# A change to a kernel

A Trainium2 kernel in raw Bass for eight cores. Each change is traced through the code before it is run; then its result is given, and at the end why.

## The inputs

From the reference program:

~~~python
D_MODEL = 1024
BATCH = 1
SEQ = 1024
DEPTH = 2
CHUNK = 64
N_A_LAYERS = DEPTH // 2
N_B_LAYERS = DEPTH - N_A_LAYERS
POOL_WINDOWS = (2, 4, 8, 16)
N_POOL_GROUPS = len(POOL_WINDOWS)
POOL_GROUP_DIM = D_MODEL // N_POOL_GROUPS
HEAD_DIM = 64
N_HEADS = D_MODEL // HEAD_DIM
N_KV_HEADS = 4
GROUP = N_HEADS // N_KV_HEADS
WINDOW = 128
WINDOW_CHUNKS = WINDOW // CHUNK
BAND = WINDOW_CHUNKS * CHUNK
N_BUCKETS = 32
MAX_DISTANCE = 128
D_FF = 4 * D_MODEL
EPS = 1e-6
NEG_INF = -1e30
kernel_name = "yoco_pool_swa_sink_hybrid"
_drawn_inputs = setup_inputs
def setup_inputs(seed: int = 0) -> dict:
    key = jax.random.key(seed)
    ks = jax.random.split(key, 17)
    f32 = jnp.float32
    nrm = lambda k, shp, sc: jax.random.normal(k, shp, f32) * sc
    qd = N_HEADS * HEAD_DIM
    kvd = 2 * N_KV_HEADS * HEAD_DIM
    return {
        "x": nrm(ks[0], (BATCH, SEQ, D_MODEL), 1.0),
        "norm_mix_g": 1.0 + nrm(ks[1], (DEPTH, D_MODEL), 0.02),
        "norm_mlp_g": 1.0 + nrm(ks[2], (DEPTH, D_MODEL), 0.02),
        "pool_w": nrm(ks[3], (N_A_LAYERS, N_POOL_GROUPS, POOL_GROUP_DIM, POOL_GROUP_DIM), POOL_GROUP_DIM ** -0.5),
        "pool_scale": 1.0 + nrm(ks[4], (N_A_LAYERS, D_MODEL), 0.02),
        "norm_kv_g": 1.0 + nrm(ks[5], (D_MODEL,), 0.02),
        "w_kv": nrm(ks[6], (D_MODEL, kvd), D_MODEL ** -0.5),
        "b_kv": nrm(ks[7], (kvd,), 0.02),
        "w_q": nrm(ks[8], (N_B_LAYERS, D_MODEL, qd), D_MODEL ** -0.5),
        "b_q": nrm(ks[9], (N_B_LAYERS, qd), 0.02),
        "sinks": nrm(ks[10], (N_B_LAYERS, N_HEADS), 1.0),
        "rel_bias": nrm(ks[11], (N_BUCKETS, N_HEADS), 0.5),
        "w_o": nrm(ks[12], (N_B_LAYERS, qd, D_MODEL), qd ** -0.5),
        "b_o": nrm(ks[13], (N_B_LAYERS, D_MODEL), 0.02),
        "w_up": nrm(ks[14], (DEPTH, D_MODEL, D_FF), D_MODEL ** -0.5),
        "w_down": nrm(ks[15], (DEPTH, D_FF, D_MODEL), D_FF ** -0.5),
        "norm_f_g": 1.0 + nrm(ks[16], (D_MODEL,), 0.02),
    }
def setup_inputs(seed=0):
    import zlib
    import numpy as np
    out = dict(_drawn_inputs(seed))
    spreads = {}
    factors = {'norm_mix_g': 3.763,
     'pool_scale': 3.856,
     'norm_kv_g': 26.237,
     'b_kv': 116.383,
     'b_q': 8.0,
     'sinks': 64.0,
     'b_o': 112.192,
     'norm_f_g': 23.167,
     'norm_mlp_g': 5.879,
     'rel_bias': 3.649}
    for name, (base, spread) in spreads.items():
        noise = np.random.default_rng([zlib.crc32(name.encode()), seed]).standard_normal(out[name].shape)
        drawn = base * np.exp(spread * noise) if base else spread * noise
        out[name] = __import__('jax').numpy.asarray(drawn.astype(out[name].dtype))
    for name, factor in factors.items():
        out[name] = (out[name] * factor).astype(out[name].dtype)
    return out
~~~

## The kernel

This version passes the check below. Parts that the changes do not touch are left out, as marked.

~~~python
from contextlib import ExitStack
import concourse.bass as bass
import numpy as np
from concourse import mybir
F32 = mybir.dt.float32
F32R = mybir.dt.float32r
ALU = mybir.AluOpType
ACT = mybir.ActivationFunctionType
AX = mybir.AxisListType
P = 128
CORES = 8
SEQ, D, D_FF = 1024, 1024, 4096
DC = D // P
FC = D_FF // P
CHUNK, HEAD_DIM, N_HEADS, N_KV, GROUP = 64, 64, 16, 4, 4
BAND = 2 * CHUNK
KV_D = N_KV * HEAD_DIM
WINDOWS = (2, 4, 8, 16)
GROUP_DIM = D // len(WINDOWS)
N_BUCKETS, MAX_DISTANCE = 32, 128
N_DIAG = 192
EPS = 1e-6
NEG_INF = -1e30
TOK = SEQ // CORES
HALO = CHUNK
L0 = HALO + TOK
LOOK = max(WINDOWS)
OUT_T = L0 // 2
IN_T = OUT_T + LOOK
HB = 512
PIECE = 1024
RAW = 10
SPLIT = 9
UP0 = 0
DOWN0 = UP0 + FC
K0 = DOWN0 + FC
Q0 = K0 + 1
K1 = Q0 + DC // 2
Q1 = K1 + 1
V = Q1 + DC // 2
O = V + 2
UP1 = O + DC
DOWN1 = UP1 + FC
PIECES = DOWN1 + FC
LAST = (slice(0, HB), slice(HB, HB + HB // 2), slice(HB + HB // 2, D))
FINAL = (slice(0, 640), slice(640, D))
WARM_UP, WARM_N = 2, 384
G_MIX0, G_MLP0, G_KV, G_MIX1, G_MLP1, POOL_SCALE = (DC * i for i in range(6))
SINK = 6 * DC
B_K = SINK + N_HEADS // 2
B_Q = B_K + 2
B_O = B_Q + DC
MASK = B_O + DC
N_COLS = MASK + 1
def split_behind(pair):
    def first(i):
        return UP0 + 2 * i + min(SPLIT, SPLIT - 4 + i // 3)
    return range(first(pair), first(pair + 1))
def t5_diagonals():
    n = 127 - np.arange(N_DIAG - 1)
    half = N_BUCKETS // 2
    ret = (n < 0).astype(np.int32) * half
    n = np.abs(n)
    max_exact = half // 2
    large = max_exact + (np.log(np.maximum(n, 1) / max_exact)
                         / np.log(MAX_DISTANCE / max_exact) * (half - max_exact)).astype(np.int32)
    ret = ret + np.where(n < max_exact, n, np.minimum(large, half - 1))
    one_hot = np.zeros((N_BUCKETS, N_DIAG), np.float32)
    one_hot[ret, np.arange(N_DIAG - 1)] = 1.0
    return one_hot
def pool_bands(core):
    bands = np.zeros((IN_T, 2, len(WINDOWS), OUT_T), np.float32)
    i, o = np.arange(IN_T)[:, None], np.arange(OUT_T)[None, :]
    lag = o + LOOK - i
    for tile in range(2):
        pos = TOK * core - HALO + OUT_T * tile + o
        for g, w in enumerate(WINDOWS):
            count = np.where(pos >= 0, np.minimum(pos + 1, w), w).astype(np.float32)
            bands[:, tile, g] = ((lag >= 0) & (lag < w)) / count - (lag == 0)
    return bands
def trunk(nc, x_tok, bands_in_ap, cols_in, pool_w_in, weights, b_v, norm_f_g, rel_bias,
          one_hot_in, ident_in, out):
    ctx = ExitStack()
    with ctx:
        def sb(name, shape, dt=F32):
            return ctx.enter_context(nc.sbuf_tensor(name, shape, dt))
        def sem(name):
            return ctx.enter_context(nc.semaphore(name))
        raw = sb("raw", [P, RAW, PIECE])
        split = sb("split", [P, SPLIT, 2, PIECE], F32R)
        hT = sb("hT", [P, DC, L0])
        h = sb("h", [P, D])
        acts = sb("acts", [P, DC, 2 * L0], F32R)
        q_acts = sb("q_acts", [P, DC, 2 * TOK], F32R)
        tmp_a, tmp_s = sb("tmp_a", [P, 2, HB]), sb("tmp_s", [P, 2, HB])
        squares = sb("squares", [P, 2, L0])
        square_sum = sb("square_sum", [P, L0])
        inv_var0 = sb("inv_var0", [P, L0])
        var1, rstd1 = sb("var1", [P, 2]), sb("rstd1", [P, 2])
        neg_half = sb("neg_half", [P, 2])
        bias = sb("bias", [P, N_HEADS // 2, BAND])
        cols = sb("cols", [P, N_COLS])
        zeros = acts[:, :, :].rearrange("p c n -> p (c n)")[:, 0:WARM_N].bitcast(F32)
        ident, mean_ones = sb("ident", [P, P]), sb("mean_ones", [P, P])
        x_sumsq, x_var, x_rstd = sb("x_sumsq", [P, 2]), sb("x_var", [P, 2]), sb("x_rstd", [P, 2])
        mean3, inv_var3 = sb("mean3", [P, 2]), sb("inv_var3", [P, 2])
        mean4, var4, rstd4 = sb("mean4", [P, 3]), sb("var4", [P, 1]), sb("rstd4", [P, 1])
        neg_max, denom, inv_denom = (sb(n, [P, 4, 4]) for n in ("neg_max", "denom", "inv_denom"))
        with ExitStack() as pooling:
            def sb_pool(name, shape, dt=F32):
                return pooling.enter_context(nc.sbuf_tensor(name, shape, dt))
            sb_pool("behind", [P, FC // 3, 2 * L0])
            x = sb_pool("x", [IN_T, 2, D])
            pool_w = sb_pool("pool_w", [P, 2 * len(WINDOWS), GROUP_DIM])
            bands = sb_pool("bands", [IN_T, 2, len(WINDOWS) * OUT_T])
            bands_r = sb_pool("bands_r", [IN_T, 2, len(WINDOWS) * OUT_T])
            diff = sb_pool("diff", [P, DC, L0])
            one_hot = sb_pool("one_hot", [N_BUCKETS, N_DIAG])
            rel = sb_pool("rel", [N_BUCKETS, N_HEADS])
            diag = sb_pool("diag", [N_HEADS, N_DIAG])
        with ExitStack() as attention:
            def sb_attn(name, shape, dt=F32):
                return attention.enter_context(nc.sbuf_tensor(name, shape, dt))
            kT = sb_attn("kT", [P, 2, L0])
            v = sb_attn("v", [P, 2, KV_D])
# ... lines 126 to 128 left out
            probsT = sb_attn("probsT", [P, 2, 4 * P])
            o_acts = sb_attn("o_acts", [P, DC, 2 * TOK], F32R)
        with ExitStack() as layer1:
            def sb_layer1(name, shape, dt=F32):
                return layer1.enter_context(nc.sbuf_tensor(name, shape, dt))
            sq1 = sb_layer1("sq1", [P, FC, 2 * TOK], F32R)
            gf_row, bv_row = sb_layer1("gf_row", [P, D]), sb_layer1("bv_row", [P, KV_D])
            bias_first = sb_layer1("bias_first", [P, N_HEADS // 2, CHUNK])
        sq0 = sb("sq0", [P, FC, 2 * L0], F32R)
        acts1 = acts[:, :, :].rearrange("p c n -> p (c n)")[:, 0:DC * 2 * TOK].rearrange(
            "p (c n) -> p c n", n=2 * TOK)
        gained = tmp_s[:, :, :].rearrange("p a b -> p (a b)")
        x_squares = tmp_s[:, :, :].rearrange("p a b -> p (a b)")
        h3_squares = bias[:, :, :].rearrange("p (a h) b -> p a (h b)", a=2)
        banks = ctx.enter_context(nc.psum_tensor("banks", [P, 8, HB], F32))
        bank = [banks[:, i, :] for i in range(8)]
        DIAG = bank[1]
        X_T = 4
        DIFF = 0
        MEAN0, MEAN1, RSTD1 = bank[0], bank[0], bank[0]
        KEYS = 4
        Q_OUT = (bank[6], bank[7])
        H_T, VALUES = 0, 2
        Q_T = (bank[1], bank[6])
        PROBS_T = bank[6]
        PV = (bank[7], bank[3], bank[4], bank[5])
        O_OUT = 2
        H3_T = 4
        DOWN_OUT = (banks[:, 2, :], banks[:, 3, 0:HB // 2], banks[:, 7, 0:HB // 2])
        def pool_bank(c):
            return (4 + c) % 8
        def up0_banks(pair):
            return (4, 6, 2)[pair % 3]
        def down0_bank(d):
            return d % 4
        def score_banks(a):
            return (4, 0)[a % 2]
        def up1_bank(b):
            return 4 + (b - 1) % 3 if b else 0
        def sqT_bank(b):
            return 1 - b % 2
        diag_dram = nc.dram_tensor("diag_dram", [N_HEADS, CHUNK, N_DIAG], F32, kind="Internal").ap()
        x_in = [sem(f"x_in{t}") for t in range(2)]
        bands_in = [sem(f"bands_in{t}") for t in range(2)]
        cols_in_sem, pool_w_in_sem, xT_full, xT_copied = (
            sem(n) for n in ("cols_in", "pool_w_in", "xT_full", "xT_copied"))
        rel_in, ident_in_sem, bv_in, gf_in = (sem(n) for n in ("rel_in", "ident_in", "bv_in", "gf_in"))
        raw_in = [sem(f"raw_in{i}") for i in range(RAW // 2)]
        w_hi, w_lo = sem("w_hi"), sem("w_lo")
        multiplied = sem("multiplied")
        zeros_set, consts_set, x_squared, x_var_done, x_rstd_done = (
            sem(n) for n in ("zeros_set", "consts_set", "x_squared", "x_var_done", "x_rstd_done"))
        bands_scaled, diff_full, diff_act, diff_dve = (
            sem(n) for n in ("bands_scaled", "diff_full", "diff_act", "diff_dve"))
        pool_full, h1_done, a_hi, a_lo = (sem(n) for n in ("pool_full", "h1_done", "a_hi", "a_lo"))
        h1_squared, h1_summed, mean0_full, var0_done = (
            sem(n) for n in ("h1_squared", "h1_summed", "mean0_full", "var0_done"))
        diag_full, diag_copied, diag_out, bias_in = (
            sem(n) for n in ("diag_full", "diag_copied", "diag_out", "bias_in"))
        up_copied, up_summed, up_squared, up_hi, up_lo = (
            sem(n) for n in ("up_copied", "up_summed", "up_squared", "up_hi", "up_lo"))
        down_copied, down_summed, h2_done, kvq_hi, kvq_lo = (
            sem(n) for n in ("down_copied", "down_summed", "h2_done", "kvq_hi", "kvq_lo"))
        h2_squared, h2_summed, h2_biased, mean1_full, var1_done, rstd1_done, rstd1_full = (
            sem(n) for n in ("h2_squared", "h2_summed", "h2_biased", "mean1_full", "var1_done", "rstd1_done",
                             "rstd1_full"))
        k_copied, k_summed, k_scaled, k_out, v_full, v_out = (
            sem(n) for n in ("k_copied", "k_summed", "k_scaled", "k_out", "v_full", "v_out"))
        q_out = [sem(f"q_out{half}") for half in range(2)]
        hT_full, h2_out, qT_full, qT_out = (sem(n) for n in ("hT_full", "h2_out", "qT_full", "qT_out"))
        sinks_set, scores_full, logits_done, exp_done, probs_done = (
            sem(n) for n in ("sinks_set", "scores_full", "logits_done", "exp_done", "probs_done"))
        pT_full, pT_copied, pv_full, o_hi, o_lo = (
            sem(n) for n in ("pT_full", "pT_copied", "pv_full", "o_hi", "o_lo"))
        o_full, h3_done, h3_squared, h3T_full, h3_hi, h3_lo = (
            sem(n) for n in ("o_full", "h3_done", "h3_squared", "h3T_full", "h3_hi", "h3_lo"))
        relu_done, sq_done, sqT_full, sq_hi, sq_lo = (
            sem(n) for n in ("relu_done", "sq_done", "sqT_full", "sq_hi", "sq_lo"))
        down_full, h4_done, h4_squared, h4_gained, mean4_summed, var4_done, rstd4_done = (
            sem(n) for n in ("down_full", "h4_done", "h4_squared", "h4_gained", "mean4_summed", "var4_done",
                             "rstd4_done"))
        final_done = [sem(f"final_done{e}") for e in range(len(FINAL))]
        out_done = sem("out_done")
        dve_step = sem("dve_step")
        block = ctx.enter_context(nc.Block())
        @block.sync
        def _(sp):
            sp.dma_start(x[:, 0, :], x_tok[0]).then_inc(x_in[0], 16)
            sp.dma_start(ident[:, :], ident_in).then_inc(ident_in_sem, 16)
            sp.dma_start(x[:, 1, :], x_tok[1]).then_inc(x_in[1], 16)
            for t in range(2):
                sp.dma_start(bands[:, t, :], bands_in_ap[t]).then_inc(bands_in[t], 16)
            sp.dma_start(cols[:, :], cols_in).then_inc(cols_in_sem, 16)
            sp.dma_start(pool_w[:, :, :], pool_w_in).then_inc(pool_w_in_sem, 16)
            for j in range(PIECES // 2):
                slot = j % (RAW // 2)
                if 2 * j >= RAW:
                    sp.wait_ge(w_lo, 2 * j + 2 - RAW)
                sp.dma_start(raw[:, 2 * slot:2 * slot + 2, :], weights[j].rearrange(
                    "p (e n) -> p e n", e=2)).then_inc(raw_in[slot], 16)
            for e in (1, 0):
                sp.wait_ge(final_done[e], 1)
                sp.dma_start(out[:, FINAL[e]], h[:, FINAL[e]]).then_inc(out_done, 16)
            sp.wait_ge(out_done, len(FINAL) * 16)
        @block.gpsimd
        def _(pool):
            pool.dma_start(rel[:, :], rel_bias).then_inc(rel_in, 16)
            pool.dma_start(one_hot[:, :], one_hot_in).then_inc(rel_in, 16)
            pool.memset(neg_half[:, :], -0.5)
            pool.memset(mean_ones[:, :], 1.0 / D).then_inc(consts_set, 1)
            pool.wait_ge(consts_set, 1)
            for t in range(2):
                pool.wait_ge(x_squared, t + 1)
                pool.tensor_scalar(x_var[0:IN_T, t:t + 1], x_sumsq[0:IN_T, t:t + 1], 1.0 / D, EPS, ALU.mult,
                                   ALU.add).then_inc(x_var_done, 1)
                pool.wait_ge(x_var_done, t + 1)
                pool.tensor_tensor(x_rstd[0:IN_T, t:t + 1], x_var[0:IN_T, t:t + 1], neg_half[0:IN_T, 0:1],
                                   ALU.pow).then_inc(x_rstd_done, 1)
            pool.wait_ge(diag_copied, 1)
            pool.dma_start(diag_dram, diag[:, :].rearrange("h (a n) -> h a n", a=1).to_broadcast(
                [N_HEADS, CHUNK, N_DIAG])).then_inc(diag_out, 16)
            pool.wait_ge(diag_out, 16)
            for r in range(2):
                skewed = bass.AP(diag_dram.tensor, r * CHUNK * N_DIAG + CHUNK - 1,
                                 [[N_DIAG - 1, CHUNK], [2 * CHUNK * N_DIAG, N_HEADS // 2], [1, BAND]])
                pool.dma_start(bias[CHUNK * r:CHUNK * r + CHUNK, :, :], skewed).then_inc(bias_in, 16)
            pool.wait_ge(multiplied, K0)
            for a in range(4):
                pairs = 4 * (a // 2)
                pool.tensor_copy(probs[:, a, :, BAND], cols[:, SINK + pairs:SINK + pairs + 4]).then_inc(
                    sinks_set, 1)
            pool.dma_start(bv_row[:, :], b_v.partition_broadcast(P)).then_inc(bv_in, 16)
            pool.dma_start(gf_row[:, :], norm_f_g.partition_broadcast(P)).then_inc(gf_in, 16)
            pool.wait_ge(var1_done, 1)
            pool.tensor_tensor(rstd1[:, :], var1[:, :], neg_half[:, :], ALU.pow).then_inc(rstd1_done, 1)
            pool.wait_ge(var4_done, 1)
            pool.tensor_tensor(rstd4[:, :], var4[:, :], neg_half[:, 0:1], ALU.pow).then_inc(rstd4_done, 1)
        @block.scalar
        def _(act):
            def gain(first, c):
                return cols[:, first + c:first + c + 1]
            def split_hi(p):
                if p >= PIECES:
                    return
                if p >= SPLIT:
                    act.wait_ge(multiplied, p - SPLIT + 1)
                j = p // 2
                act.wait_ge(raw_in[j % (RAW // 2)], 16 * (j // (RAW // 2) + 1))
                act.activation(split[:, p % SPLIT, 0, :], raw[:, p % RAW, :], ACT.Copy).then_inc(w_hi, 1)
            for t in range(2):
                act.wait_ge(x_in[t], 16)
                if t:
                    act.wait_ge(x_squared, t)
                act.activation(x_squares[0:IN_T, :], x[:, t, :], ACT.Square,
                               accum_out=x_sumsq[0:IN_T, t:t + 1]).then_inc(x_squared, 1)
            for i in range(4):
                t, k = i // 2, i % 2
                act.wait_ge(xT_full, i + 1)
                x_half = bank[X_T + i][:, 0:4 * IN_T].rearrange("p (c n) -> p c n", n=IN_T)
                act.activation(hT[:, 4 * k:4 * k + 4, t * OUT_T:(t + 1) * OUT_T], x_half[:, :, LOOK:IN_T],
                               ACT.Copy).then_inc(xT_copied, 1)
            act.wait_ge(cols_in_sem, 16)
            for c in (0, 1, 4, 5):
                act.wait_ge(diff_full, 2 * (c // 2) + 2)
                act.activation(diff[:, c, :], banks[:, DIFF + c // 2, (c % 2) * L0:(c % 2 + 1) * L0], ACT.Copy,
                               scale=gain(G_MIX0, c)).then_inc(diff_act, 1)
# ... lines 295 to 301 left out
            def square_h1(c):
                if c >= 2:
                    act.wait_ge(h1_summed, c - 1)
                act.activation(squares[:, c % 2, :], hT[:, c, :], ACT.Square).then_inc(h1_squared, 1)
            for pair in range(FC // 2):
                f = 2 * pair
                b = up0_banks(pair)
                act.wait_ge(multiplied, UP0 + f + 2)
                if pair >= 2:
                    act.wait_ge(up_squared, pair - 1)
                act.activation(tmp_a[:, pair % 2, 0:2 * L0].rearrange("p (a n) -> p a n", a=2),
                               banks[:, b:b + 2, L0:2 * L0], ACT.Copy).then_inc(up_copied, 1)
                early, *late = split_behind(pair)
# ... lines 315 to 327 left out
            def copy_down0(d):
                act.wait_ge(multiplied, DOWN0 + 4 * d + 4)
                if d == 0:
                    act.wait_ge(up_lo, FC // 2)
                if d >= 2:
                    act.wait_ge(h2_done, d - 1)
                act.activation(tmp_a[:, d % 2, 0:L0], bank[down0_bank(d)][:, L0:2 * L0],
                               ACT.Copy).then_inc(down_copied, 1)
            def kvq_high(d):
                act.wait_ge(h2_done, d + 1)
                act.activation(acts[:, d, 0:L0], hT[:, d, :], ACT.Copy, scale=gain(G_KV, d))
                act.activation(q_acts[:, d, 0:TOK], hT[:, d, HALO:L0], ACT.Copy,
                               scale=gain(G_MIX1, d)).then_inc(kvq_hi, 1)
                if d >= 2:
                    act.wait_ge(h2_summed, d - 1)
                act.activation(squares[:, d % 2, :], hT[:, d, :], ACT.Square).then_inc(h2_squared, 1)
            def add_output_bias(d):
                act.wait_ge(kvq_lo, d + 1)
                act.wait_ge(h2_squared, d + 1)
                act.activation(hT[:, d, HALO:L0], hT[:, d, HALO:L0], ACT.Identity,
                               bias=gain(B_O, d)).then_inc(h2_biased, 1)
# ... lines 349 to 369 left out
            for i in range(2):
                act.activation(kT[:, i, :], tmp_s[:, 0, i * L0:(i + 1) * L0], ACT.Identity,
                               bias=cols[:, B_K + i:B_K + i + 1]).then_inc(k_out, 1)
            def copy_qT(i):
                act.wait_ge(qT_full, i + 1)
                for g in range(GROUP):
                    tile = GROUP * i + g
                    last = act.activation(qT[:, i, :, g, :], Q_T[i][:, g * P:(g + 1) * P].rearrange(
                        "p (n t) -> p n t", n=2), ACT.Identity, bias=cols[:, B_Q + tile:B_Q + tile + 1])
                last.then_inc(qT_out, 1)
            def exponentials(a):
                act.wait_ge(logits_done, a + 1)
                for s in range(4):
                    row = probs[:, a, s, 0:BAND + 1]
                    last = act.activation(row, row, ACT.Exp, bias=neg_max[:, a, s:s + 1],
                                          accum_out=denom[:, a, s:s + 1])
                last.then_inc(exp_done, 1)
            def copy_probsT(a):
                act.wait_ge(pT_full, a + 1)
                if a >= 2:
                    act.wait_ge(pv_full, a - 1)
                act.activation(probsT[:, a % 2, :], PROBS_T, ACT.Copy).then_inc(pT_copied, 1)
            def copy_stream(e):
                act.wait_ge(hT_full, e + 1)
                act.activation(h[:, e * HB:(e + 1) * HB], bank[H_T + e], ACT.Copy).then_inc(h2_out, 1)
            def output_high(a):
                i, n = a // 2, a % 2
                act.wait_ge(pv_full, a + 1)
                act.activation(o_acts[:, 4 * i:4 * i + 4, n * CHUNK:(n + 1) * CHUNK],
                               PV[a][:, 0:256].rearrange("p (g t) -> p g t", t=CHUNK),
                               ACT.Copy).then_inc(o_hi, 1)
# ... lines 401 to 427 left out
            def h3_high(c):
                act.wait_ge(h3T_full, c // 2 + 1)
                act.activation(acts1[:, c, 0:TOK], bank[H3_T + c // 2][:, (c % 2) * P:(c % 2 + 1) * P],
                               ACT.Copy, scale=gain(G_MLP1, c)).then_inc(h3_hi, 1)
            def square_h3(half):
                act.activation(h3_squares[:, half, :], h[:, half * HB:(half + 1) * HB], ACT.Square, scale=D ** -0.5,
                               accum_out=mean3[:, half:half + 1]).then_inc(h3_squared, 1)
            for c in range(DC):
                h3_high(c)
            def relu_squared(b):
                act.wait_ge(multiplied, UP1 + 4 * b + 4)
                if b >= 2:
                    act.wait_ge(sqT_full, b - 1)
                act.activation(tmp_a[:, b % 2, :], bank[up1_bank(b)], ACT.Relu).then_inc(relu_done, 1)
                act.wait_ge(relu_done, b + 1)
                act.activation(tmp_s[:, b % 2, :], tmp_a[:, b % 2, :], ACT.Square).then_inc(sq_done, 1)
            def squares_high(b):
                act.wait_ge(sqT_full, b + 1)
                act.activation(sq1[:, 4 * b:4 * b + 4, 0:TOK], bank[sqT_bank(b)].rearrange(
                    "p (a n) -> p a n", a=4), ACT.Copy).then_inc(sq_hi, 1)
# ... lines 448 to 461 left out
            for e, part in enumerate(LAST):
                act.wait_ge(h4_done, e + 1)
                if e:
                    act.wait_ge(h4_squared, e)
                act.activation(tmp_a[:, 0, 0:part.stop - part.start], h[:, part], ACT.Square, scale=D ** -0.5,
                               accum_out=mean4[:, e:e + 1]).then_inc(h4_squared, 1)
            act.wait_ge(rstd4_done, 1)
            act.wait_ge(h4_gained, len(LAST))
            act.activation(h[:, FINAL[1]], gained[:, FINAL[1]], ACT.Copy, scale=rstd4[:, :]).then_inc(
                final_done[1], 1)
        @block.tensor
        def _(pe):
            def part(p, q_, n):
                return split[:, p % SPLIT, q_, :].rearrange("p (c n) -> p c n", n=n)
            pe.wait_ge(zeros_set, 1)
            for _ in range(WARM_UP):
                pe.matmul(bank[0][:, 0:WARM_N], zeros[:, 0:P], zeros[:, :], start=True, stop=True)
            pe.wait_ge(ident_in_sem, 16)
            for t in range(2):
                pe.wait_ge(x_in[t], 16)
                for c in range(DC):
                    mm = pe.transpose(bank[X_T + 2 * t + c // 4][:, (c % 4) * IN_T:(c % 4 + 1) * IN_T],
                                      x[:, t, c * P:(c + 1) * P], ident[0:IN_T, 0:IN_T])
                    if c % 4 == 3:
                        mm.then_inc(xT_full, 1)
            for t in range(2):
                pe.wait_ge(x_in[t], 16)
                pe.wait_ge(bands_scaled, t + 1)
                for c in range(DC):
                    g = c // 2
                    mm = pe.matmul(banks[:, DIFF + g, (c % 2) * L0 + t * OUT_T:(c % 2) * L0 + (t + 1) * OUT_T],
                                   x[:, t, c * P:(c + 1) * P], bands_r[:, t, g * OUT_T:(g + 1) * OUT_T],
                                   start=True, stop=True)
                    if t:
                        mm.then_inc(diff_full, 1)
            pe.wait_ge(pool_w_in_sem, 16)
            for c in range(DC):
                g, m = c // 2, c % 2
                pe.wait_ge((diff_act, diff_dve)[g % 2], 2 * (g // 2) + 2)
# ... lines 501 to 505 left out
                mm.then_inc(pool_full, 1)
            def high_weights(p, dst, moving, chunks=range(8), first=True):
                hi = part(p, 0, P)
                pe.wait_ge(w_hi, p + 1)
                for c in chunks:
                    pe.matmul(dst[:, 0:2 * L0], hi[:, c, :], moving[:, c, :], start=first and c == 0, stop=False)
            def low_weights(p, dst, moving, last=True):
                lo = part(p, 1, P)
                pe.wait_ge(w_lo, p + 1)
                for c in range(8):
                    mm = pe.matmul(dst[:, 0:L0], lo[:, c, :], moving[:, c, 0:L0], start=False,
                                   stop=last and c == 7)
                return mm
# ... lines 519 to 528 left out
            for f in range(4, FC):
                pair = f // 2
                dst = bank[up0_banks(pair) + f % 2]
                if f == 4:
                    pe.wait_ge(h1_done, DC)
                elif f % 2 == 0 and pair >= 3:
                    pe.wait_ge(up_summed, pair - 2)
                high_weights(UP0 + f, dst, acts)
                low_weights(UP0 + f, dst, acts).then_inc(multiplied, 1)
                if f == 7:
                    pe.wait_ge(rel_in, 2 * 16)
                    pe.matmul(DIAG[0:N_HEADS, 0:N_DIAG], rel[:, :], one_hot[:, :], start=True,
                              stop=True).then_inc(diag_full, 1)
                if f == 19:
                    pe.wait_ge(consts_set, 1)
                    pe.wait_ge(h1_summed, DC)
                    pe.matmul(MEAN0[:, 0:L0], mean_ones[:, :], square_sum[:, :], start=True,
                              stop=True).then_inc(mean0_full, 1)
            for d in range(DC):
                for j in range(4):
                    if d == 0:
                        pe.wait_ge(up_lo, 4 * j + 4)
                    if d == 0 and j == 0:
                        pe.wait_ge(var0_done, 1)
                    if j == 0 and d >= 4:
                        pe.wait_ge(down_summed, d - 3)
                    p, squares8 = DOWN0 + 4 * d + j, sq0[:, 8 * j:8 * j + 8, :]
                    high_weights(p, bank[down0_bank(d)], squares8, first=j == 0)
                    low_weights(p, bank[down0_bank(d)], squares8, last=j == 3).then_inc(multiplied, 1)
            def key_chunk(c):
                p = K0 if c < 4 else K1
                hi, lo = part(p, 0, KV_D), part(p, 1, KV_D)
                pe.wait_ge(kvq_lo, c + 1)
                pe.wait_ge(w_lo, p + 1)
                for i in range(2):
                    dst, k_cols = bank[KEYS + i], slice(i * P, (i + 1) * P)
                    pe.matmul(dst[:, 0:2 * L0], hi[:, c % 4, k_cols], acts[:, c, :], start=c == 0, stop=False)
                    mm = pe.matmul(dst[:, 0:L0], lo[:, c % 4, k_cols], acts[:, c, 0:L0], start=False,
                                   stop=c == DC - 1)
                return mm
            def three_passes(dst, x_hi, x_lo, p, w, start, stop):
                pe.wait_ge(w_lo, p + 1)
                pe.matmul(dst, x_hi, split[:, p % SPLIT, 0, w], start=start, stop=False)
                pe.matmul(dst, x_lo, split[:, p % SPLIT, 0, w], start=False, stop=False)
                return pe.matmul(dst, x_hi, split[:, p % SPLIT, 1, w], start=False, stop=stop)
            def query_chunk(half, c):
                pe.wait_ge(kvq_lo, c + 1)
                return three_passes(Q_OUT[half], q_acts[:, c, 0:TOK], q_acts[:, c, TOK:2 * TOK],
                                    (Q0, Q1)[half] + c // 2, slice(c % 2 * HB, (c % 2 + 1) * HB), c == 0,
                                    c == DC - 1)
            def value_chunk(n, c):
                return three_passes(bank[VALUES + n][:, 0:KV_D], acts[:, c, CHUNK * n:CHUNK * n + P],
                                    acts[:, c, L0 + CHUNK * n:L0 + CHUNK * n + P], V + c // 4,
                                    slice(c % 4 * KV_D, (c % 4 + 1) * KV_D), c == 0, c == DC - 1)
# ... lines 583 to 601 left out
            def transpose_queries(half):
                pe.wait_ge(q_out[half], 1)
                for g in range(GROUP):
                    tile = GROUP * half + g
                    mm = pe.transpose(Q_T[half][:, g * P:(g + 1) * P], q[:, tile * P:(tile + 1) * P], ident[:, :])
                mm.then_inc(qT_full, 1)
# ... lines 608 to 624 left out
            def transpose_probs(a):
                pe.wait_ge(probs_done, a + 1)
                if a == 0:
                    pe.wait_ge(qT_out, 2)
                else:
                    pe.wait_ge(pT_copied, a)
                for s in range(4):
                    mm = pe.transpose(PROBS_T[:, s * P:(s + 1) * P], probs[:, a, s, 0:BAND], ident[:, :])
                mm.then_inc(pT_full, 1)
            def weighted_values(a):
# ... lines 635 to 642 left out
                for s in range(2):
                    k = 2 * i + s
                    mm = pe.matmul(PV[a][HEAD_DIM * s:HEAD_DIM * (s + 1), 0:256],
                                   v[:, n, k * HEAD_DIM:(k + 1) * HEAD_DIM],
                                   probsT[:, a % 2, s * 256:(s + 1) * 256], start=True, stop=True)
                mm.then_inc(pv_full, 1)
            def transpose_stream(e):
                pe.wait_ge(h2_biased, DC)
                pe.wait_ge(logits_done, 4)
                for d in range(4 * e, 4 * e + 4):
                    mm = pe.transpose(bank[H_T + e][:, (d % 4) * P:(d % 4 + 1) * P], hT[:, d, HALO:L0],
                                      ident[:, :])
                mm.then_inc(hT_full, 1)
            def output_chunk(c, halves=(0, 1)):
                for e in halves:
                    mm = three_passes(bank[O_OUT + e], o_acts[:, c, 0:TOK], o_acts[:, c, TOK:2 * TOK], O + c,
                                      slice(e * HB, (e + 1) * HB), c == 0, c == DC - 1)
                return mm
            query_chunk(1, 0)
            query_chunk(1, 1).then_inc(multiplied, 1)
            query_chunk(1, 2)
            pe.wait_ge(ident_in_sem, 16)
            pe.wait_ge(rstd1_done, 1)
            pe.matmul(RSTD1[:, 0:P], rstd1[:, 0:1].to_broadcast([P, P]), ident[:, :], start=True, stop=True)
            pe.matmul(RSTD1[:, P:L0], rstd1[:, 1:2].to_broadcast([P, P]), ident[:, P - HALO:P], start=True,
                      stop=True).then_inc(rstd1_full, 1)
            query_chunk(1, 3).then_inc(multiplied, 1)
            query_chunk(1, 4)
            query_chunk(1, 5).then_inc(multiplied, 1)
            transpose_queries(0)
            query_chunk(1, 6)
            query_chunk(1, 7).then_inc(multiplied, 1)
            scores(0)
            transpose_queries(1)
# ... lines 677 to 708 left out
            def transpose_h3(b):
                pe.wait_ge(h3_done, b // 2 + 1)
                for k in range(2):
                    c = 2 * b + k
                    mm = pe.transpose(bank[H3_T + b][:, k * P:(k + 1) * P], h[:, c * P:(c + 1) * P], ident[:, :])
                mm.then_inc(h3T_full, 1)
# ... lines 715 to 725 left out
            def transpose_squares(b):
                pe.wait_ge(sq_done, b + 1)
                if b >= 2:
                    pe.wait_ge(sq_lo, b - 1)
                for k in range(4):
                    mm = pe.transpose(bank[sqT_bank(b)][:, k * P:(k + 1) * P], tmp_s[:, b % 2, k * P:(k + 1) * P],
                                      ident[:, :])
                mm.then_inc(sqT_full, 1)
# ... lines 734 to 757 left out
            def down_chunk(k, e):
                return three_passes(DOWN_OUT[e], sq1[:, k, 0:TOK], sq1[:, k, TOK:2 * TOK], DOWN1 + k, LAST[e],
                                    k == 0, k == FC - 1)
# ... lines 761 to 778 left out
        def _(dve):
            steps = [0]
            def then_next(ins):
                steps[0] += 1
                ins.then_inc(dve_step, 1)
                dve.wait_ge(dve_step, steps[0])
            def gain(first, c):
                return cols[:, first + c:first + c + 1]
            def split_lo(p):
                if p >= PIECES:
                    return
                dve.wait_ge(w_hi, p + 1)
                dve.tensor_tensor(split[:, p % SPLIT, 1, :], raw[:, p % RAW, :],
                                  split[:, p % SPLIT, 0, :].bitcast(F32), ALU.subtract).then_inc(w_lo, 1)
            dve.memset(zeros, 0.0).then_inc(zeros_set, 1)
            for t in range(2):
                dve.wait_ge(bands_in[t], 16)
                dve.wait_ge(x_rstd_done, t + 1)
                dve.tensor_scalar(bands_r[:, t, :], bands[:, t, :], x_rstd[0:IN_T, t:t + 1], None,
                                  ALU.mult).then_inc(bands_scaled, 1)
            dve.wait_ge(cols_in_sem, 16)
            for c in (2, 3, 6, 7):
                dve.wait_ge(diff_full, 2 * (c // 2) + 2)
                dve.tensor_scalar(diff[:, c, :], banks[:, DIFF + c // 2, (c % 2) * L0:(c % 2 + 1) * L0],
                                  gain(G_MIX0, c), None, ALU.mult).then_inc(diff_dve, 1)
            def a_low(c):
                dve.wait_ge(h1_done, c + 1)
                dve.wait_ge(a_hi, c + 1)
                dve.scalar_tensor_tensor(acts[:, c, L0:2 * L0], hT[:, c, :], gain(G_MLP0, c),
                                         acts[:, c, 0:L0].bitcast(F32), ALU.mult, ALU.subtract).then_inc(a_lo, 1)
            dve.wait_ge(xT_copied, 4)
            for c in range(DC):
                dve.wait_ge(pool_full, c + 1)
                dve.scalar_tensor_tensor(hT[:, c, :], bank[pool_bank(c)][:, 0:L0],
                                         gain(POOL_SCALE, c), hT[:, c, :], ALU.mult, ALU.add).then_inc(h1_done, 1)
                if c >= 2:
                    a_low(c - 2)
# ... lines 816 to 819 left out
            def sum_squares(squared, summed, c):
                dve.wait_ge(squared, c + 1)
                if c == 0:
                    dve.tensor_copy(square_sum[:, :], squares[:, 0, :]).then_inc(summed, 1)
                else:
                    dve.wait_ge(summed, c)
                    dve.tensor_tensor(square_sum[:, :], square_sum[:, :], squares[:, c % 2, :],
                                      ALU.add).then_inc(summed, 1)
            for pair in range(FC // 2):
                f = 2 * pair
                b = up0_banks(pair)
                t = tmp_a[:, pair % 2, 0:2 * L0].rearrange("p (a n) -> p a n", a=2)
                s = tmp_s[:, pair % 2, 0:2 * L0].rearrange("p (a n) -> p a n", a=2)
                dve.wait_ge(up_copied, pair + 1)
                dve.tensor_tensor(t, banks[:, b:b + 2, 0:L0], t, ALU.add).then_inc(up_summed, 1)
                dve.wait_ge(up_summed, pair + 1)
                if pair >= 2:
                    dve.wait_ge(up_hi, pair - 1)
                dve.scalar_tensor_tensor(s, t, 0.0, t, ALU.max, ALU.mult).then_inc(up_squared, 1)
                early, *late = split_behind(pair)
                split_lo(early)
# ... lines 841 to 848 left out
                if pair == 10:
                    dve.wait_ge(mean0_full, 1)
                    dve.tensor_scalar(inv_var0[:, :], MEAN0[:, 0:L0], EPS, None, ALU.add).then_inc(var0_done, 1)
                    dve.wait_ge(var0_done, 1)
                    then_next(dve.reciprocal(inv_var0[:, :], inv_var0[:, :]))
            def add_down0(d):
                t = tmp_a[:, d % 2, 0:L0]
                dve.wait_ge(down_copied, d + 1)
                dve.tensor_tensor(t, bank[down0_bank(d)][:, 0:L0], t, ALU.add).then_inc(down_summed, 1)
                dve.wait_ge(down_summed, d + 1)
                then_next(dve.tensor_tensor(t, t, inv_var0[:, :], ALU.mult))
                dve.tensor_tensor(hT[:, d, :], hT[:, d, :], t, ALU.add).then_inc(h2_done, 1)
            def kvq_low(d):
                dve.wait_ge(h2_done, d + 1)
# ... lines 863 to 888 left out
            keys = tmp_s[:, 0, 0:2 * L0].rearrange("p (a n) -> p a n", a=2)
            dve.tensor_tensor(keys, banks[:, KEYS:KEYS + 2, 0:L0], keys, ALU.add).then_inc(k_summed, 1)
            dve.wait_ge(mean1_full, 1)
            dve.tensor_scalar(var1[:, :], MEAN1[:, 0:2], EPS, None, ALU.add).then_inc(var1_done, 1)
            split_lo(O)
            dve.wait_ge(rstd1_full, 1)
            dve.wait_ge(k_summed, 1)
            dve.tensor_tensor(keys, keys, RSTD1[:, 0:L0].rearrange("p (a n) -> p a n", a=1).to_broadcast(
                [P, 2, L0]), ALU.mult).then_inc(k_scaled, 1)
            def values_out(n):
                if n == 0:
                    dve.wait_ge(v_full, 1)
                else:
                    dve.wait_ge(multiplied, O)
                dve.wait_ge(bv_in, 16)
                dve.scalar_tensor_tensor(v[:, n, :], bank[VALUES + n][:, 0:KV_D], rstd1[:, n:n + 1],
                                         bv_row[:, :], ALU.mult, ALU.add).then_inc(v_out, 1)
            dve.wait_ge(multiplied, K1)
            dve.tensor_scalar(q[:, 0:HB], Q_OUT[0], rstd1[:, 1:2], None, ALU.mult).then_inc(q_out[0], 1)
            for p in range(O + 1, O + 4):
                split_lo(p)
            def logits(a):
# ... lines 911 to 923 left out
                dve.tensor_reduce(neg_max[:, a, :], probs[:, a, :, 0:BAND + 1], AX.X, ALU.max,
                                  negate=True).then_inc(logits_done, 1)
            def softmax(a):
                dve.wait_ge(exp_done, a + 1)
                then_next(dve.reciprocal(inv_denom[:, a, :], denom[:, a, :]))
                w = probs[:, a, :, 0:BAND]
                dve.tensor_tensor(w, w, inv_denom[:, a, :].rearrange("p (a b) -> p a b", b=1).to_broadcast(
                    [P, 4, BAND]), ALU.mult).then_inc(probs_done, 1)
            def output_low(a):
                i, n = a // 2, a % 2
                dve.wait_ge(o_hi, a + 1)
                dve.tensor_tensor(o_acts[:, 4 * i:4 * i + 4, TOK + n * CHUNK:TOK + (n + 1) * CHUNK],
                                  PV[a][:, 0:256].rearrange("p (g t) -> p g t", t=CHUNK),
                                  o_acts[:, 4 * i:4 * i + 4, n * CHUNK:(n + 1) * CHUNK].bitcast(F32),
                                  ALU.subtract).then_inc(o_lo, 1)
# ... lines 939 to 958 left out
            def h3_low(c):
                dve.wait_ge(h3_hi, 2 * (c // 2) + 2)
                dve.scalar_tensor_tensor(acts1[:, c, TOK:2 * TOK],
                                         bank[H3_T + c // 2][:, (c % 2) * P:(c % 2 + 1) * P], gain(G_MLP1, c),
                                         acts1[:, c, 0:TOK].bitcast(F32), ALU.mult,
                                         ALU.subtract).then_inc(h3_lo, 1)
            def add_output(e):
                hs = h[:, e * HB:(e + 1) * HB]
                dve.wait_ge(h2_out, e + 1)
                dve.tensor_tensor(hs, bank[O_OUT + e], hs, ALU.add).then_inc(h3_done, 1)
            dve.wait_ge(o_full, 1)
            add_output(0)
# ... lines 971 to 981 left out
            def squares_low(b):
                dve.wait_ge(sq_hi, b + 1)
                dve.tensor_tensor(sq1[:, 4 * b:4 * b + 4, TOK:2 * TOK], bank[sqT_bank(b)].rearrange(
                    "p (a n) -> p a n", a=4), sq1[:, 4 * b:4 * b + 4, 0:TOK].bitcast(F32),
                    ALU.subtract).then_inc(sq_lo, 1)
# ... lines 987 to 997 left out
            for p in range(DOWN1 + 10, PIECES):
                split_lo(p)
            dve.wait_ge(gf_in, 16)
            for e, part in enumerate(LAST):
                if e < len(LAST) - 1:
# ... lines 1003 to 1005 left out
                dve.scalar_tensor_tensor(h[:, part], DOWN_OUT[e], inv_var3[:, 1:2], h[:, part], ALU.mult,
                                         ALU.add).then_inc(h4_done, 1)
                dve.wait_ge(h4_done, e + 1)
                dve.tensor_tensor(gained[:, part], h[:, part], gf_row[:, part], ALU.mult).then_inc(h4_gained, 1)
            dve.wait_ge(h4_squared, 2)
            dve.tensor_tensor(mean4[:, 0:1], mean4[:, 0:1], mean4[:, 1:2], ALU.add).then_inc(mean4_summed, 1)
            dve.wait_ge(h4_squared, 3)
            dve.wait_ge(mean4_summed, 1)
            dve.tensor_scalar(var4[:, :], mean4[:, 0:1], mean4[:, 2:3], EPS, ALU.add,
                              ALU.add).then_inc(var4_done, 1)
            dve.wait_ge(rstd4_done, 1)
            dve.wait_ge(h4_gained, 3)
            dve.tensor_scalar(h[:, FINAL[0]], gained[:, FINAL[0]], rstd4[:, :], None,
                              ALU.mult).then_inc(final_done[0], 1)
def kernel(**inputs):
    import numpy as _np
# ... lines 1022 to 1025 left out
    def columns(g):
        return g.reshape(DC, P).T
    def pair_heads(w, axis):
        w = _np.moveaxis(w, axis, 0)
        w = w.reshape(2, 2, GROUP, HEAD_DIM, *w.shape[1:]).swapaxes(1, 2).reshape(w.shape)
        return _np.moveaxis(w, 0, axis)
    def pieces(w, rows, width):
        r, c = w.shape
        w = w.reshape(r // rows, rows // P, P, c // width, width)
        return w.transpose(3, 0, 2, 1, 4).reshape(-1, P, PIECE)
# ... lines 1036 to 1074 left out
    args = [nc.dram_tensor(f"in_{name}", feeds[0][f"in_{name}"].shape, _mybir.dt.float32,
# ... lines 1076 to 1078 left out
    args.append(nc.dram_tensor("out_y", (TOK, D), _mybir.dt.float32, kind="ExternalOutput").ap())
# ... lines 1080 to 1083 left out
~~~

## The check

Each version is built for the chip and then run in the instruction-level simulator with its race detector on. The run must end, and the outputs must be finite and agree with the reference within bounds. A version can fail by a data race, a semaphore race, a deadlock, NaN or inf, wrong values, a read of memory that it has not written, or a refusal by the build. The simulator fills memory that was never written with NaN and refuses most reads of bytes that still belong to an earlier tile.

## Change 1, to the kernel above

~~~diff
--- before.py
+++ after.py
@@ -1,9 +1,11 @@
+import math
 from contextlib import ExitStack
 import concourse.bass as bass
 import numpy as np
 from concourse import mybir
 F32 = mybir.dt.float32
 F32R = mybir.dt.float32r
+BF16 = mybir.dt.bfloat16
 ALU = mybir.AluOpType
 ACT = mybir.ActivationFunctionType
 AX = mybir.AxisListType
@@ -44,7 +46,7 @@
 PIECES = DOWN1 + FC
 LAST = (slice(0, HB), slice(HB, HB + HB // 2), slice(HB + HB // 2, D))
 FINAL = (slice(0, 640), slice(640, D))
-WARM_UP, WARM_N = 2, 384
+WARM_UP, FILL, WARM_N = 4, 1, 384
 G_MIX0, G_MLP0, G_KV, G_MIX1, G_MLP1, POOL_SCALE = (DC * i for i in range(6))
 SINK = 6 * DC
 B_K = SINK + N_HEADS // 2
@@ -102,7 +104,7 @@
         cols = sb("cols", [P, N_COLS])
         zeros = acts[:, :, :].rearrange("p c n -> p (c n)")[:, 0:WARM_N].bitcast(F32)
         ident, mean_ones = sb("ident", [P, P]), sb("mean_ones", [P, P])
-        x_sumsq, x_var, x_rstd = sb("x_sumsq", [P, 2]), sb("x_var", [P, 2]), sb("x_rstd", [P, 2])
+        x_sumsq, x_rstd = sb("x_sumsq", [P, 2]), sb("x_rstd", [P, 2])
         mean3, inv_var3 = sb("mean3", [P, 2]), sb("inv_var3", [P, 2])
         mean4, var4, rstd4 = sb("mean4", [P, 3]), sb("var4", [P, 1]), sb("rstd4", [P, 1])
         neg_max, denom, inv_denom = (sb(n, [P, 4, 4]) for n in ("neg_max", "denom", "inv_denom"))
@@ -110,7 +112,7 @@
             def sb_pool(name, shape, dt=F32):
                 return pooling.enter_context(nc.sbuf_tensor(name, shape, dt))
             sb_pool("behind", [P, FC // 3, 2 * L0])
-            x = sb_pool("x", [IN_T, 2, D])
+            x = sb_pool("x", [IN_T, 2, D + 16])
             pool_w = sb_pool("pool_w", [P, 2 * len(WINDOWS), GROUP_DIM])
             bands = sb_pool("bands", [IN_T, 2, len(WINDOWS) * OUT_T])
             bands_r = sb_pool("bands_r", [IN_T, 2, len(WINDOWS) * OUT_T])
@@ -138,7 +140,7 @@
         acts1 = acts[:, :, :].rearrange("p c n -> p (c n)")[:, 0:DC * 2 * TOK].rearrange(
             "p (c n) -> p c n", n=2 * TOK)
         gained = tmp_s[:, :, :].rearrange("p a b -> p (a b)")
-        x_squares = tmp_s[:, :, :].rearrange("p a b -> p (a b)")
+        x_squares = [tile[0:IN_T, :, :].rearrange("p a b -> p (a b)").bitcast(BF16) for tile in (tmp_s, tmp_a)]
         h3_squares = bias[:, :, :].rearrange("p (a h) b -> p a (h b)", a=2)
         banks = ctx.enter_context(nc.psum_tensor("banks", [P, 8, HB], F32))
         bank = [banks[:, i, :] for i in range(8)]
@@ -172,12 +174,12 @@
         bands_in = [sem(f"bands_in{t}") for t in range(2)]
         cols_in_sem, pool_w_in_sem, xT_full, xT_copied = (
             sem(n) for n in ("cols_in", "pool_w_in", "xT_full", "xT_copied"))
-        rel_in, ident_in_sem, bv_in, gf_in = (sem(n) for n in ("rel_in", "ident_in", "bv_in", "gf_in"))
+        rel_in, ident_set, bv_in, gf_in = (sem(n) for n in ("rel_in", "ident_set", "bv_in", "gf_in"))
         raw_in = [sem(f"raw_in{i}") for i in range(RAW // 2)]
         w_hi, w_lo = sem("w_hi"), sem("w_lo")
         multiplied = sem("multiplied")
-        zeros_set, consts_set, x_squared, x_var_done, x_rstd_done = (
-            sem(n) for n in ("zeros_set", "consts_set", "x_squared", "x_var_done", "x_rstd_done"))
+        zeros_set, consts_set, x_padded, x_squared, x_rstd_done = (
+            sem(n) for n in ("zeros_set", "consts_set", "x_padded", "x_squared", "x_rstd_done"))
         bands_scaled, diff_full, diff_act, diff_dve = (
             sem(n) for n in ("bands_scaled", "diff_full", "diff_act", "diff_dve"))
         pool_full, h1_done, a_hi, a_lo = (sem(n) for n in ("pool_full", "h1_done", "a_hi", "a_lo"))
@@ -213,12 +215,8 @@
         block = ctx.enter_context(nc.Block())
         @block.sync
         def _(sp):
-            sp.dma_start(x[:, 0, :], x_tok[0]).then_inc(x_in[0], 16)
-            sp.dma_start(ident[:, :], ident_in).then_inc(ident_in_sem, 16)
-            sp.dma_start(x[:, 1, :], x_tok[1]).then_inc(x_in[1], 16)
             for t in range(2):
-                sp.dma_start(bands[:, t, :], bands_in_ap[t]).then_inc(bands_in[t], 16)
-            sp.dma_start(cols[:, :], cols_in).then_inc(cols_in_sem, 16)
+                sp.dma_start(x[:, t, 0:D], x_tok[t]).then_inc(x_in[t], 16)
             sp.dma_start(pool_w[:, :, :], pool_w_in).then_inc(pool_w_in_sem, 16)
             for j in range(PIECES // 2):
                 slot = j % (RAW // 2)
@@ -232,18 +230,18 @@
             sp.wait_ge(out_done, len(FINAL) * 16)
         @block.gpsimd
         def _(pool):
+            pool.memset(ident[:, :], 1.0).then_inc(consts_set, 1)
+            pool.memset(neg_half[:, :], -0.5).then_inc(consts_set, 1)
+            pool.wait_ge(consts_set, 2)
+            pool.affine_select(ident[:, :], ident[:, :], [[-1, P]], ALU.is_equal, 0.0, base=0,
+                               channel_multiplier=1).then_inc(ident_set, 1)
+            pool.memset(mean_ones[:, :], 1.0 / D).then_inc(consts_set, 1)
+            for t in range(2):
+                pool.wait_ge(x_squared, t + 1)
+                pool.tensor_tensor(x_rstd[0:IN_T, t:t + 1], x_sumsq[0:IN_T, t:t + 1], neg_half[0:IN_T, 0:1],
+                                   ALU.pow).then_inc(x_rstd_done, 1)
             pool.dma_start(rel[:, :], rel_bias).then_inc(rel_in, 16)
             pool.dma_start(one_hot[:, :], one_hot_in).then_inc(rel_in, 16)
-            pool.memset(neg_half[:, :], -0.5)
-            pool.memset(mean_ones[:, :], 1.0 / D).then_inc(consts_set, 1)
-            pool.wait_ge(consts_set, 1)
-            for t in range(2):
-                pool.wait_ge(x_squared, t + 1)
-                pool.tensor_scalar(x_var[0:IN_T, t:t + 1], x_sumsq[0:IN_T, t:t + 1], 1.0 / D, EPS, ALU.mult,
-                                   ALU.add).then_inc(x_var_done, 1)
-                pool.wait_ge(x_var_done, t + 1)
-                pool.tensor_tensor(x_rstd[0:IN_T, t:t + 1], x_var[0:IN_T, t:t + 1], neg_half[0:IN_T, 0:1],
-                                   ALU.pow).then_inc(x_rstd_done, 1)
             pool.wait_ge(diag_copied, 1)
             pool.dma_start(diag_dram, diag[:, :].rearrange("h (a n) -> h a n", a=1).to_broadcast(
                 [N_HEADS, CHUNK, N_DIAG])).then_inc(diag_out, 16)
@@ -276,10 +274,12 @@
                 act.wait_ge(raw_in[j % (RAW // 2)], 16 * (j // (RAW // 2) + 1))
                 act.activation(split[:, p % SPLIT, 0, :], raw[:, p % RAW, :], ACT.Copy).then_inc(w_hi, 1)
             for t in range(2):
+                act.dma_start(bands[:, t, :], bands_in_ap[t]).then_inc(bands_in[t], 16)
+            act.dma_start(cols[:, :], cols_in).then_inc(cols_in_sem, 16)
+            act.wait_ge(x_padded, 1)
+            for t in range(2):
                 act.wait_ge(x_in[t], 16)
-                if t:
-                    act.wait_ge(x_squared, t)
-                act.activation(x_squares[0:IN_T, :], x[:, t, :], ACT.Square,
+                act.activation(x_squares[t][:, 0:D + 1], x[:, t, 0:D + 1], ACT.Square,
                                accum_out=x_sumsq[0:IN_T, t:t + 1]).then_inc(x_squared, 1)
             for i in range(4):
                 t, k = i // 2, i % 2
@@ -476,7 +476,7 @@
             pe.wait_ge(zeros_set, 1)
             for _ in range(WARM_UP):
                 pe.matmul(bank[0][:, 0:WARM_N], zeros[:, 0:P], zeros[:, :], start=True, stop=True)
-            pe.wait_ge(ident_in_sem, 16)
+            pe.wait_ge(ident_set, 1)
             for t in range(2):
                 pe.wait_ge(x_in[t], 16)
                 for c in range(DC):
@@ -484,8 +484,9 @@
                                       x[:, t, c * P:(c + 1) * P], ident[0:IN_T, 0:IN_T])
                     if c % 4 == 3:
                         mm.then_inc(xT_full, 1)
-            for t in range(2):
-                pe.wait_ge(x_in[t], 16)
+                if t == 0:
+                    for _ in range(FILL):
+                        pe.matmul(bank[0][:, 0:WARM_N], zeros[:, 0:P], zeros[:, :], start=True, stop=True)
                 pe.wait_ge(bands_scaled, t + 1)
                 for c in range(DC):
                     g = c // 2
@@ -540,7 +541,7 @@
                     pe.matmul(DIAG[0:N_HEADS, 0:N_DIAG], rel[:, :], one_hot[:, :], start=True,
                               stop=True).then_inc(diag_full, 1)
                 if f == 19:
-                    pe.wait_ge(consts_set, 1)
+                    pe.wait_ge(consts_set, 3)
                     pe.wait_ge(h1_summed, DC)
                     pe.matmul(MEAN0[:, 0:L0], mean_ones[:, :], square_sum[:, :], start=True,
                               stop=True).then_inc(mean0_full, 1)
@@ -661,7 +662,7 @@
             query_chunk(1, 0)
             query_chunk(1, 1).then_inc(multiplied, 1)
             query_chunk(1, 2)
-            pe.wait_ge(ident_in_sem, 16)
+            pe.wait_ge(ident_set, 1)
             pe.wait_ge(rstd1_done, 1)
             pe.matmul(RSTD1[:, 0:P], rstd1[:, 0:1].to_broadcast([P, P]), ident[:, :], start=True, stop=True)
             pe.matmul(RSTD1[:, P:L0], rstd1[:, 1:2].to_broadcast([P, P]), ident[:, P - HALO:P], start=True,
@@ -791,11 +792,12 @@
                 dve.tensor_tensor(split[:, p % SPLIT, 1, :], raw[:, p % RAW, :],
                                   split[:, p % SPLIT, 0, :].bitcast(F32), ALU.subtract).then_inc(w_lo, 1)
             dve.memset(zeros, 0.0).then_inc(zeros_set, 1)
+            dve.memset(x[:, :, D:D + 1], math.sqrt(D * EPS)).then_inc(x_padded, 1)
             for t in range(2):
                 dve.wait_ge(bands_in[t], 16)
                 dve.wait_ge(x_rstd_done, t + 1)
-                dve.tensor_scalar(bands_r[:, t, :], bands[:, t, :], x_rstd[0:IN_T, t:t + 1], None,
-                                  ALU.mult).then_inc(bands_scaled, 1)
+                dve.tensor_scalar(bands_r[:, t, :], bands[:, t, :], x_rstd[0:IN_T, t:t + 1], math.sqrt(D),
+                                  ALU.mult, ALU.mult).then_inc(bands_scaled, 1)
             dve.wait_ge(cols_in_sem, 16)
             for c in (2, 3, 6, 7):
                 dve.wait_ge(diff_full, 2 * (c // 2) + 2)
~~~

### Trace

1. The diff, hunk by hunk.
- `import math` and `BF16` are added.
- `WARM_UP` goes from 2 to 4, and `FILL = 1` is new.
- `x_var` is dropped.
- `x` becomes `[IN_T, 2, D + 16]`.
- `x_squares` becomes two BF16 views, over `tmp_s` and `tmp_a`.
- Semaphores: `ident_in_sem` becomes `ident_set`, `x_var_done` goes, `x_padded` comes.
- Sync: x loads go to `x[:, t, 0:D]`; the ident, bands and cols loads leave this queue.
- Pool: ident is built on chip, `consts_set` now reaches 3, one pow makes `x_rstd`, and the `rel`/`one_hot` loads come later.
- ACT: bands and cols loads are issued, `x_padded` is awaited, and squares cover D+1 elements.
- PE: waits are renamed, FILL is added, and the two t loops merge.
- DVE: the pad memset, and a second factor `math.sqrt(D)`.

2. Space and overlays. x grows from 8192 to 8320 bytes a partition, +128. The pooling tensors share bytes with `sq0`, which is entered after that stack closes. Relative to the common base, `behind` is 10·384·4 = 15360, x ends at 23680, `pool_w` at 31872, `bands` at 34944, `bands_r` at 38016, `diff` at 44160, `one_hot` at 44928, `rel` at 44992 and `diag` at 45760. `sq0` is 49152, still the larger, so the top does not rise.
Does the shift put a live tensor under an earlier `sq0` chunk? A chunk is 1536 bytes. x covers chunks 10..15 in both versions, `pool_w` 15..20, `bands` 20..22, `bands_r` 22..24, `diff` 24..28, `one_hot` 28..29, and `rel` and `diag` 29. The chunk sets are identical, so the waits on `sq0` chunks protect the same tensors.

3. Arithmetic of the norm. The pad is sqrt(1024·1e-6) = 0.032, whose square is 0.001024 = D·EPS. The sum is therefore D·(var+EPS). Pow -0.5 gives rstd/32, and DVE multiplies by `x_rstd` and then by `math.sqrt(D)` = 32. The result equals the old `x_rstd`. For zero halo rows the sum is 0.001024, finite.

4. The pad's ordering. `dve.memset(x[:, :, D:D + 1], ...)` writes columns 1024 of both t; the DMAs write 0..1023, which are disjoint bytes. ACT reads `x[:, t, 0:D + 1]` after `wait_ge(x_padded, 1)` and `wait_ge(x_in[t], 16)`. Columns D+1..D+15 are never read by a printed line. Both writers are thus ahead of the read.

5. The square outputs. The tile holds 2·512 = 1024 fp32, which is 2048 BF16; 1025 are written. Partitions 0..111 match on both sides, and the output is SBUF, so the 4-byte PSUM write rule does not apply. Does BF16 output spoil the sum? `accum_out` goes to the F32 `x_sumsq`, and the Trainium skill's activation-table page says the accumulator adds the fp32 results. Even rounded terms would average to a very small error over 1025 elements.
The removed `wait_ge(x_squared, t)` protected one shared output; now t=0 uses `tmp_s`, t=1 `tmp_a`, and the accumulators are separate columns. The first later write of `tmp_a` in the printed code is the pair-0 copy behind `multiplied`, which follows `bands_scaled` 2, and hence both squares. The same chain covers `tmp_s`. No overwrite is loose here.

6. Pool. ident and neg_half memsets each increment `consts_set`; `wait_ge(consts_set, 2)` needs both, so the in-place `affine_select` reads finished bytes across Q7 cores. With value p − j compared equal to 0, it keeps 1.0 on the diagonal and puts 0.0 elsewhere. `ident_set` reaches 1. mean_ones then raises `consts_set` to 3, and the PE at f = 19 waits for 3, a value needing all three.
Pow t=0 reads `neg_half` after the wait of 2 and `x_sumsq` after `x_squared` 1. Pow t=1 waits for 2. `x_var` has no remaining reader in the printed text. `x_rstd_done` steps 1, 2 from one engine, with DVE waiting t+1. The rel and one_hot loads end in `rel_in` = 32, exactly what the PE awaits at f = 7.

7. Engine rules for the new operands. ACT issuing DMAs is the HWDGE path. Each bands semaphore and the cols semaphore has one DMA and is awaited at 16. `tensor_scalar` takes an fp32 [P,1] pointer and an immediate, legal on VectorE. The Trainium skill does not say anything on `affine_select`; its operands are SBUF only, so Pool can reach them.

8. PE order, t = 0. Four warm-ups write bank 0 columns 0..383. Transposes go to banks 4 and 5, raising `xT_full` to 2. FILL writes bank 0 again from `zeros`. After `bands_scaled` 1, eight matmuls write columns 0..95 and 192..287 of banks 0..3.
t = 1: transposes go to banks 6 and 7, `xT_full` reaches 4, then columns 96..191 and 288..383 are written with `diff_full` going to 8.
Does FILL destroy data? It precedes every diff write, and the PSUM page of the Trainium skill says PE writes land in issue order. Does `start=True` at t = 1 damage t = 0's columns? That page says it clears bits and not data, and no matmul there accumulates.
`zeros` lies in `acts`: the low-part writer waits for `h1_done`, which needs pool matmuls after FILL. The high-part writer lies in omitted lines, and is not guessed at.

9. Bank sharing. While PE writes banks 0..3 or 6..7, ACT may read banks 4 and 5. It reads bank 4+i only at `xT_full` i+1, and no PE instruction returns to it before pooling. Pool output c = 0 uses bank 4 after `diff_act` ≥ 2, which ACT raises after all four xT copies in its FIFO. For c = 4, bank 0, the wait is `diff_act` ≥ 4, past the reads of chunks 0 and 1. Bank 1 (c = 5) was read by DVE chunks 2 and 3, covered by g = 1's `diff_dve` ≥ 2. These separations survive the merge.

10. Deadlock. PE now blocks on `bands_scaled` 1 before t=1's transposes. That needs `bands_in[0]`, issued first on ACT, then `x_rstd_done` 1, Pool, `x_squared` 1, and ACT's first square, which needs `x_in[0]` and `x_padded`. DVE raises `x_padded` before any wait. ACT reaches xT copies only after both squares, which need nothing from PE. Pool's later DMAs need only its own pows. The chain has no cycle, and the removed second `x_in[t]` wait is covered by the one at the loop's head.

11. Remaining names. `ident_in` stays a parameter but is not read, so no tensor loses its writer. The second ident use waits on `ident_set`. Other users of ident, such as `transpose_queries`, run later in the PE queue after the first such wait. Users in omitted lines, and kernel, kvq_low, logits, scores and weighted_values, are partly unseen and not judged.

12. Weighing. No printed line leaves a fault. The riskiest new access is ACT's read of the padded column with BF16 square output; `act.wait_ge(x_padded, 1)` and the separate `x_squares[t]` buffers close it. A small risk remains in builder checks on the bitcast and the accumulating BF16 output. The forecast is a pass.

Verdict before the run: it passes the check (chance of passing: 91 in 100).

### Result

The version passed the check. It also gave the right result on a Trainium2 chip.

## Why change 1 passed

A near version deadlocked:

~~~text
DeadlockException: Deadlock detected!
simulate(): machine quiescent with 8 timeline(s) still parked — deadlock:
  Core 0: PE is stuck at I-2406 (EventSemaphore, just before kernel.py:667): ident_set (Sem109) is 1 and must be >= 16. Everything found on this core that adds to it has run; PL I-208 (TensorScalarAffineSelect, kernel.py:236) is the last in program order.
  Core 0: PL is stuck at I-231 (TensorTensor, kernel.py:263): var4_done (Sem196) is 0 and must be >= 1. DVE I-4117 (TensorScalarPtr, kernel.py:1016) would add 1, but comes 142 instructions after I-3853, where DVE is stuck.
[cut]
~~~

From that version to this one:

~~~diff
--- before.py
+++ after.py
@@ -1,4 +1,4 @@
+import math
 from contextlib import ExitStack
-import math
 import concourse.bass as bass
 import numpy as np
@@ -663,5 +663,5 @@
             query_chunk(1, 1).then_inc(multiplied, 1)
             query_chunk(1, 2)
-            pe.wait_ge(ident_set, 16)
+            pe.wait_ge(ident_set, 1)
             pe.wait_ge(rstd1_done, 1)
             pe.matmul(RSTD1[:, 0:P], rstd1[:, 0:1].to_broadcast([P, P]), ident[:, :], start=True, stop=True)
~~~

The easiest place to break was the replacement of the identity's DMA by work on Pool. A DMA raises its semaphore by 16. Now the only increment is `channel_multiplier=1).then_inc(ident_set, 1)`, so the count ends at 1. Both PE waits had to change in threshold as well as in name, and both did: one before the first transposes, one after `query_chunk(1, 2)`. The latter, `pe.wait_ge(ident_set, 1)`, is the line the near version lacks.

There it reads `pe.wait_ge(ident_set, 16)`. The message says PE is stuck at I-2406: `ident_set` "is 1 and must be >= 16", everything found that adds to it has run, and PL I-208 (TensorScalarAffineSelect) is the last. PE therefore never issues the `RSTD1` matmuls. DVE is parked at I-3853, and Pool waits at I-231 for `var4_done`. The move of `import math` is inert.

The deciding rule is that a wait can end only if the increments present reach its value; the message and the code's counts show it. That a DMA counts 16 and a compute instruction may count 1 comes from the skill pages. In the kernel before the change, 16 was right because a DMA raised `ident_in_sem` by 16.

The near version on a chip: not run.

The trace in hindsight. Step 6 decided it: "`ident_set` reaches 1". Step 11 left the matter short: it says only that the second use "waits on `ident_set`", without setting its threshold of 1 against that count, though this is where the near version stopped.

Step 10 is false in "Pool's later DMAs need only its own pows": that holds for the `rel` and `one_hot` loads, but the `diag_dram` store waits for `diag_copied`, and later ones for `diag_out` and `multiplied`. No cycle follows.

Steps 2, 8 and 11 rested partly on left-out lines: the `sq0` chunk waits, the high-part writer of `acts`, and unseen ident users. The pass settles for this run the doubts over the builder and the BF16 square output with its accumulator.

To carry over. When a DMA that fills a constant is replaced by compute instructions, list every wait on its semaphore, late ones included, and compare each threshold with the new total of increments.
